# A change to a kernel

A Trainium2 kernel in raw Bass. Each change is traced through the code before it is run; then its result is given, and at the end why.

## The inputs

From the reference program:

~~~python
D_MODEL = 1024
BATCH = 1
SEQ = 512
DEPTH = 2
GRID_W = 64
CTX_LEN = 256
D_FF = 4 * D_MODEL
N_MOD = 6
MLA_HEADS = 8
QK_NOPE = 64
QK_ROPE = 32
QK_DIM = QK_NOPE + QK_ROPE
V_DIM = 64
MLA_WIDTH = MLA_HEADS * V_DIM
Q_LORA = 256
KV_LORA = 128
AXIS_DIM = QK_ROPE // 2
ROPE_THETA = 10000.0
Q_BLOCK = 128
SM_SCALE = 1.0 / math.sqrt(QK_DIM)
CONF_WIDTH = 256
CONF_K = 31
SC_WIDTH = 256
SC_K = 3
MIX_WIDTH = MLA_WIDTH + CONF_WIDTH + SC_WIDTH
Q_END = Q_LORA
KV_START = Q_END
KV_END = KV_START + KV_LORA
ROPE_END = KV_END + QK_ROPE
CONF_END = ROPE_END + 2 * CONF_WIDTH
IN_WIDTH = CONF_END + 3 * SC_WIDTH
EPS = 1e-6
DN_HEADS = 4
DN_DK = 128
DN_DV = 128
DN_CONV = 4
DN_CHUNK = 64
DN_WIDTH = DN_HEADS * DN_DV
POOL_WINDOWS = (2, 4, 8, 16)
POOL_GROUP = 128
POOL_WIDTH = POOL_GROUP * len(POOL_WINDOWS)
SA_HEADS = 4
SA_HEAD_DIM = 128
SA_WIDTH = SA_HEADS * SA_HEAD_DIM
IDX_HEADS = 4
IDX_DIM = 64
TOPK_MAX = 256
NORM_EPS = 1e-6
N_BRANCH = 3
BRANCH_WIDTH = 512
def setup_inputs(seed=0):
    out = dict(first_inputs(seed))
    for name, value in second_inputs(seed + 1).items():
        if name != "x":
            out[name + "_2"] = value
    return out
def setup_inputs(seed=0):
    import zlib
    import numpy as np
    out = dict(_drawn_inputs(seed))
    spreads = {}
    factors = {'g_q': 7.514,
     'conf_dw_b': 5.848,
     'conf_ln_g': 3.876,
     'conf_ln_b': 8.0,
     'norm_g_2': 3.262,
     'gate_b_2': 8.0,
     'dn_onorm_2': 8.0,
     'q_norm_2': 8.0,
     'k_norm_2': 8.0}
    for name, (base, spread) in spreads.items():
        noise = np.random.default_rng([zlib.crc32(name.encode()), seed]).standard_normal(out[name].shape)
        drawn = base * np.exp(spread * noise) if base else spread * noise
        out[name] = jnp.asarray(drawn.astype(out[name].dtype))
    for name, factor in factors.items():
        out[name] = (out[name] * factor).astype(out[name].dtype)
    return out
~~~

## The kernel

This version passes the check below. Parts that the changes do not touch are left out, as marked.

~~~python
import math
from contextlib import ExitStack
import numpy as np
import concourse.bass as bass
from concourse import mybir
L = 2
NH, QD = 8, 96
BIG = 1.0e30
SMALL = -3.0e38
MARK = -3.3e38
SM1 = 1.0 / math.sqrt(96.0)
SM2 = 128.0 ** -0.5
# ... lines 13 to 88 left out
def constants():
# ... lines 90 to 116 left out
    both = np.concatenate([ar, ac], 1)
# ... lines 118 to 127 left out
    def matmul(self, o, l, r, **k):
        COUNT[0] += 2 if l.dtype == mybir.dt.float32 else 1
        return self.e.matmul(o, l, r, **k)
# ... lines 131 to 137 left out
class Engine:
    def __init__(self, eng, sem, chain, task):
        self.eng, self.sem, self.chain, self.seen, self.task = eng, sem, chain, {}, task
    def wait(self, *toks):
        for t in toks:
            if t is None:
                continue
            if isinstance(t, list):
                self.wait(*t)
                continue
            sem, value = t
            if self.seen.get(sem.name, 0) < value:
                self.seen[sem.name] = value
                self.eng.wait_ge(sem.h, value)
    def __call__(self, make, *waits):
        self.wait(*waits)
        if self.chain:
            self.wait(self.last())
# ... lines 156 to 159 left out
    def quiet(self, make, *waits):
        self.wait(*waits)
        make(self.eng)
    def dma(self, make, sem, *waits):
        self.wait(*waits)
# ... lines 165 to 167 left out
    def last(self):
        return (self.sem, self.sem.n) if self.sem.n else None
# ... lines 170 to 202 left out
def program(nc, a_wbig, a_wmod, a_x, a_ctx, a_cv, a_cols1, a_cols2, a_rows2, a_const, a_out, stop=None):
    f32, f32r = mybir.dt.float32, mybir.dt.float32r
    ALU, ACT, AX = mybir.AluOpType, mybir.ActivationFunctionType, mybir.AxisListType
# ... lines 206 to 211 left out
    with ctx:
# ... lines 213 to 218 left out
        def sb(shape, dt=f32, stack=None):
# ... lines 220 to 222 left out
            for e_ in (V, A, G, S):
                e_.wait(*toks)
# ... lines 225 to 227 left out
        V, A, G, P, S = (Engine(e, sem(n), n in ("s_v", "s_a", "s_g"), task) for e, n in ((nc.vector, "s_v"), (nc.scalar, "s_a"), (nc.gpsimd, "s_g"),
                                                        (nc.tensor, "s_p"), (nc.sync, "s_s")))
        P.eng = Px(P.eng)
        X = sb([128, 4, 1024])
# ... lines 232 to 263 left out
        def pair():
            sm = task[0].small
            n = next(n for n in sm if n % 2 == 0 and n + 1 in sm and not busy[n] and not busy[n + 1])
            sm.remove(n)
            sm.remove(n + 1)
            sm += [n, n + 1]
# ... lines 270 to 275 left out
        def bank():
            sm = task[0].small
            n = next(n for n in sm if not busy[n])
            sm.remove(n)
            sm.append(n)
            busy[n] = True
            return BK[n], n, list(bfree[n])
        def free_bank(n, *toks):
            busy[n] = False
            bfree[n] = list(toks)
# ... lines 286 to 293 stand in the diff
                due += ratio
                while left and due >= 1.0:
                    due -= 1.0
                    task[0] = side
                    left = next(other, "end") != "end"
                task[0] = main
            task[0] = side
            side.small, side.spare = list(range(4, 8)), None
            if left:
                run(other)
            task[0] = main
            main.small = [4, 5, 6, 7]
            for k_, v_ in side.lasts.items():
                main.lasts[k_] = max(main.lasts.get(k_, v_), v_, key=lambda t: t[1])
# ... lines 308 to 313 left out
        def load_rest():
            for dst, src in ((XC[:, :, :], a_ctx), (cols2[:, :, :], a_cols2), (rows2[:, :, :], a_rows2),
                             (X[:, :, :], a_x)):
# ... lines 317 to 337 left out
        def release_raw(u, *toks):
            raw_free[u % NR] = list(toks)
            released.add(u)
# ... lines 341 to 345 left out
        def split(u):
# ... lines 347 to 353 left out
            t2 = G(lambda e: e.tensor_tensor(lo, raw, hi.bitcast(f32), ALU.subtract), parts[u], t1, w_free[s])
# ... lines 355 to 362 left out
        fill = {"work": iter(()), "rate": 0.0, "due": 0.0}
        def tick():
            fill["due"] += fill["rate"]
            while fill["due"] >= 1.0:
                fill["due"] -= 1.0
                next(fill["work"], None)
        def start_fill(work, rate):
            fill.update(work=work, rate=rate, due=0.0)
            next(work)
        def gap(n):
            if task[0] is main:
                for _ in range(n):
                    next(fill["work"], None)
        def end_fill():
            run(fill["work"])
            fill["rate"] = 0.0
        later = []
        def defer(f):
            later.append(f)
# ... lines 382 to 384 left out
        def gemm(key, mode, act, T, tiles, w, evac, ready):
# ... lines 386 to 389 left out
            for kh in range(tiles // 2):
# ... lines 391 to 397 left out
                for k in range(2):
                    kk = 2 * kh + k
                    P.wait(t1, t2, ready[kk] if isinstance(ready, dict) else ready)
                    for b in range(nb):
                        if kk == 0:
                            P.wait(gfree[task[0].gb[b]])
                        for n, (wp, ap) in enumerate(((hi3, aH), (hi3, aL), (lo3, aH))):
                            if mode == "TM":
                                lhs, rhs = ap[:, kk, 128 * b:128 * b + 128], wp[:, k, :]
                                out = GB[b][:, 0:w]
                            else:
                                lhs, rhs = wp[:, k, 128 * b:128 * b + 128], ap[:, kk, 0:T]
                                out = GB[b][:, 0:T]
                            first, final = kk == 0 and n == 0, kk == tiles - 1 and n == 2
                            def mm(e, out=out, lhs=lhs, rhs=rhs, first=first, final=final):
                                return e.matmul(out, lhs, rhs, start=first, stop=final)
# ... lines 414 to 427 left out
        def rstd(out, ss, n, inv, eps, *waits):
            t = V(lambda e: e.tensor_scalar(out, ss, inv, eps, ALU.mult, ALU.add), *waits)
            return G(lambda e: e.tensor_tensor(out, out, half[:, 0:n], ALU.pow), t)
        def sumsq(src, junk, out, *waits):
            return A(lambda e: e.activation(junk, src, ACT.Square, accum_out=out), *waits)
        t0 = G(lambda e: e.memset(half[:, :], -0.5))
        for e_ in (V, A, G, P):
            e_.wait(loaded)
        P.wait(t0)
# ... lines 437 to 440 left out
        def fence():
            toks = list(task[0].lasts.values())
            for e_ in (V, A, G, P):
                e_.wait(*toks)
        s_mod = [sem(f"s_mod{n}") for n in range(16)]
        modtok = {}
        def modulation(i, slots, lo, hi):
            sc = scope()
            ring = [sb([128, 8, 128], stack=sc) for _ in range(slots)]
            rows = [sb([2, 128], stack=sc) for _ in range(2)]
            free, used = [None] * slots, [None, None]
            got = {}
            bm = c1("b_mod", i)
            def load(j):
                if j < hi:
                    n = j % slots
                    src = a_wmod[(48 * i + j) * 131072:(48 * i + j + 1) * 131072].rearrange("(p n) -> p n", p=128)
                    dst = ring[n][:, :, :].rearrange("p k n -> p (k n)")
                    got[j] = S.dma(lambda e: e.dma_start(dst, src), s_mod[n], free[n])
            def turn(j, a):
                rw = rows[j % 2]
                B, bn, w0 = bank()
                P.wait(a, w0)
                used[j % 2] = P(lambda e: e.transpose(B[:, 0:2], rw[:, :], ident[0:2, 0:2]))
                t = A(lambda e: e.activation(MODS[i][:, j, :], B[:, 0:2], ACT.Identity, bias=bm[:, j:j + 1]),
                      used[j % 2])
                free_bank(bn, t)
                derived(i, j, t)
            for j in range(lo, lo + slots):
                load(j)
            yield
            for j in range(lo, hi):
                W, rw = ring[j % slots], rows[j % 2]
                B, bn, w0 = bank()
                P.wait(got[j], scv_ready, w0)
                for k in range(8):
                    def mm(e, k=k):
                        return e.matmul(B[0:2, 0:128], SCV[:, k, :], W[:, k, :], start=(k == 0), stop=(k == 7))
                    tok = P(mm) if k == 7 else P.quiet(mm)
                a = A(lambda e: e.activation(rw[:, :], B[0:2, 0:128], ACT.Copy), tok, used[j % 2])
                free_bank(bn, a)
                free[j % slots] = tok
                if j > lo:
                    turn(j - 1, last)
                    load(j - 1 + slots)
                last = a
                yield
            turn(hi - 1, last)
            sc.close()
# ... lines 490 to 500 left out
        def first_modulation():
# ... lines 502 to 505 left out
            got, free = {}, [None] * 16
# ... lines 507 to 514 left out
            for g in range(6):
                B, bn, w0 = bank()
                P.wait(scv_ready, w0)
                for j in range(4 * g, 4 * g + 4):
                    P.wait(got[j])
# ... lines 520 to 529 left out
                P.wait(a, w0)
# ... lines 531 to 540 left out
        def store_split(src, k, dst, tmp_free, *waits):
            h, l = dst
            t1 = V(lambda e: e.tensor_copy(h, src), *waits)
            t2 = G(lambda e: e.tensor_tensor(l, src, h.bitcast(f32), ALU.subtract), t1, *waits)
            return [t1, t2]
        def prep(x, nt, scale, shift, stk, afree):
            T = 128 * nt
            A.wait(afree)
# ... lines 549 to 557 left out
            tm = [sb([128, T], stack=stk) for _ in range(2)]
            xfree, tfree = [None, None], [[], []]
            ready = {}
            for k in range(8):
# ... lines 562 to 566 left out
                P.wait(a, w0)
# ... lines 568 to 577 left out
                else:
                    e1 = A(lambda e: e.activation(f[:, :], B[:, 0:T], ACT.Identity, bias=shift(k),
                                                  scale=scale(k)), tok, tfree[k % 2])
# ... lines 581 to 585 left out
        def row_of(col, stk, *waits):
            row = sb([128, 1024], stack=stk)
            Q, qn, w0 = pair()
            P.wait(w0, *waits)
            P.wait(modtok[0], modtok.get(1))
            for j in range(8):
                tok = P(lambda e: e.matmul(Q[:, 128 * j:128 * j + 128],
                                           col[:, j:j + 1].to_broadcast([128, 128]), ident, start=True, stop=True))
# ... lines 594 to 596 left out
        def residual(x, y, nt, row, trow, stk, ready):
# ... lines 598 to 603 left out
            tr = rstd(r, task[0].st[:, 0:nt], nt, 1.0 / 1024, 1e-6, tk)
            for t in range(nt):
                a = V(lambda e: e.scalar_tensor_tensor(y[:, t, :], y[:, t, :], r[:, t:t + 1], row[:, :],
                                                       ALU.mult, ALU.mult), tr, trow)
                V(lambda e: e.tensor_tensor(x[:, t, :], x[:, t, :], y[:, t, :], ALU.add), a)
        def rotate(dst, p1, p2, co, si, tmp, waits):
            d1, d2 = dst
            ta, tb, tc, td = tmp
            a = V(lambda e: e.tensor_tensor(ta, p1, co, ALU.mult), *waits)
            b = V(lambda e: e.tensor_tensor(tb, p2, si, ALU.mult))
            c = G(lambda e: e.tensor_tensor(tc, p2, co, ALU.mult), *waits)
            d = G(lambda e: e.tensor_tensor(td, p1, si, ALU.mult))
            u = V(lambda e: e.tensor_tensor(d1, ta, tb, ALU.subtract), a, b, c, d)
            return [u, V(lambda e: e.tensor_tensor(d2, tc, td, ALU.add), c, d)]
        def transposes(out, srcs, waits):
            P.wait(*waits)
            for j, (o, s_) in enumerate(zip(out, srcs)):
                f = (lambda e, o=o, s_=s_: e.transpose(o, s_, ident))
                if j < len(srcs) - 1:
                    P.quiet(f)
                else:
                    return P(f)
        def attention1(qtm, ktm, Vb, nk, nt, Z8, stk, finish, aside):
# ... lines 627 to 630 left out
            sm = task[0].st
# ... lines 632 to 636 left out
            def load_head(h, last):
# ... lines 638 to 642 left out
                got, at = [eq], eq
                for k0 in range(0, nk, 4):
# ... lines 645 to 651 left out
                    got.append(at)
                if h < 2:
                    for k0 in range(0, nk, 4):
# ... lines 655 to 659 left out
                        got.append(at)
                free_pair(qn, [at, eq])
                kq[h] = got
            def logits(u):
                h, t = divmod(u, nt)
                b, n, m = h % 2, u % 3, u % 2
                Q, qn, w0 = pair()
                P.wait(w0, kq[h])
                for j in range(2):
                    c0, cn = j * nh, min(nh, nk * 128 - j * nh)
                    tok = P(lambda e: e.matmul(Q[:, 512 * j:512 * j + cn], QT[b][:, 128 * t:128 * t + 128],
                                               KT[b][:, c0:c0 + cn], start=True, stop=True))
                free_h[b] = [tok]
# ... lines 673 to 679 stand in the diff
            def turned(u, job):
                Q, qn, te, rs, ri = job
                n, m = u % 3, u % 2
                tn = V(lambda e: e.reciprocal(ri, rs), te)
                tok = transposes([Q[:, 128 * j:128 * j + 128] for j in range(nk)],
                                 [PP[m][:, 128 * j:128 * j + 128] for j in range(nk)], [te])
                free_p[m] = tok
# ... lines 687 to 691 left out
            def valued(u, job):
# ... lines 693 to 695 left out
                P.wait(ev)
# ... lines 697 to 705 left out
            P.wait(A.last(), V.last(), G.last())
# ... lines 707 to 723 left out
        def mix1(i, s, x, nt, Z8, qtm, ktm, Vb, zT, zsc, last_ctx):
            T = 128 * nt
# ... lines 726 to 735 left out
            yield from gemm("zt", "TM", (AH, AL), T, 8, 416, ev_z, ready)
# ... lines 737 to 740 left out
            for t in range(nt):
                sumsq(z[:, t, 0:256], J[:, :], task[0].st[:, t:t + 1], A.last())
                tk = sumsq(z[:, t, 256:384], J[:, 0:128], task[0].st[:, 4 + t:5 + t], A.last())
# ... lines 744 to 746 left out
            a = rstd(rr[:, 0:nt], task[0].st[:, 0:nt], nt, 1.0 / 256, 1e-6, tk, V.last())
            b = rstd(rr[:, 4:4 + nt], task[0].st[:, 4:4 + nt], nt, 1.0 / 128, 1e-6, tk, V.last())
# ... lines 749 to 754 left out
            for j in range(3):
# ... lines 756 to 761 left out
                zr.append(A(lambda e: e.activation(zT[:, j, 0:T], B[:, 0:T], ACT.Copy, scale=sc), tok))
                free_bank(bn, zr[-1])
            kr = z[:, 0:nt, 384:416]
            if rope:
                kv = kr.rearrange("p t (h a c) -> p t h a c", h=2, a=2)
                tmp = [sb([128, nt, 2, 8], stack=sub) for _ in range(4)]
# ... lines 768 to 773 left out
            if not last_ctx:
# ... lines 775 to 780 left out
                rt = [sb([128, 8, 2, 8], stack=sub2) for _ in range(4)]
                U = sb([128, 2, T + 30], stack=sub2)
                H2 = sb([128, 2, T + 2], stack=sub2)
                for c in range(2):
                    G(lambda e: e.memset(U[:, c, 0:15], 0.0))
                    tz = G(lambda e: e.memset(U[:, c, T + 15:T + 30], 0.0))
# ... lines 787 to 807 left out
                for c in range(2):
                    G(lambda e: e.memset(H2[:, c, 0:1], 0.0))
                    tz = G(lambda e: e.memset(H2[:, c, T + 1:T + 2], 0.0))
# ... lines 811 to 833 left out
            if not last_ctx:
                us = [use("wq"), use("wq")]
                Wq = [RAW[u % NR][:, 0:768].rearrange("p (k n) -> p k n", k=2) for u in us]
                for t in range(nt):
                    Q, qn, w0 = pair()
                    P.wait(parts[us[0]], parts[us[1]], w0, zr)
# ... lines 840 to 857 left out
            for t in range(nt):
                Q, qn, w0 = pair()
                P.wait(parts[u], w0, zr)
# ... lines 861 to 879 left out
            def put(src, c0, t, *waits):
                B, bn, w0 = bank()
                tok = transposes([B[:, 128 * c:128 * c + 128] for c in range(4)],
                                 [src[:, 128 * c:128 * c + 128] for c in range(4)], [w0, *waits])
# ... lines 884 to 926 left out
            def finish(t, o):
                src = at[:, t, :]
                B, bn, w0 = bank()
                ss, rr_ = cst[:, t, 13:14], cst[:, t, 14:15]
# ... lines 931 to 957 left out
        def mlp(i, s, x, nt):
            T = 128 * nt
# ... lines 960 to 967 left out
            for g in range(4):
# ... lines 969 to 979 left out
                for hf in range(2):
                    def ev(b, B, tok, hf=hf, g=g):
# ... lines 982 to 984 left out
                        else:
                            ytok[(b, hf)] = V(lambda e: e.tensor_tensor(y, B[:, :], y, ALU.add), tok, ytok[(b, hf)])
# ... lines 987 to 989 left out
                    bfree = yield from gemm("w2", "TM", (BH, BL), T, 8, 512, ev, done)
# ... lines 991 to 993 left out
        def ln_rows():
            for i in range(L):
                B, bn, w0 = bank()
                P.wait(w0)
                for j, name in enumerate(("conf_ln_g", "conf_ln_b")):
                    for c in range(2):
                        col = c1(name, i)[:, c:c + 1].to_broadcast([128, 128])
# ... lines 1001 to 1004 left out
        def block1():
# ... lines 1006 to 1009 left out
            for e_ in (V, A, G):
                e_.wait((s_in, s_in.n))
            ln_rows()
            for i in range(L):
# ... lines 1014 to 1021 left out
                if i == 0:
# ... lines 1023 to 1026 left out
                    start_fill(modulation(0, 4, 24, 48), 0.2)
# ... lines 1028 to 1035 left out
                        own = scope()
                Z8 = sb([128, 2048], stack=own)
                qtm = sb([128, 4, 768], stack=own)
                zsc = scope()
                zT = sb([128, 3, 512], stack=zsc)
                ready = yield from mix1(i, 0, X, 4, Z8, qtm, ktm, Vb, zT, zsc, False)
                own.close()
                stk.close()
# ... lines 1044 to 1057 stand in the diff
                if stop == f"mlp{i}":
                    return
        def silu_psum(dst, B, tok, *waits):
            a = A(lambda e: e.activation(dst, B, ACT.Tanh, scale=0.5), tok, *waits)
            b = G(lambda e: e.tensor_scalar(dst, dst, 0.5, 0.5, ALU.mult, ALU.add), a)
            return V(lambda e: e.tensor_tensor(dst, B, dst, ALU.mult), b)
        hgb = []
        def gates(i, n, hf, GT, gt, ready, gfree_):
            bt = hgb[i][:, :]
            def ev_g(b, B, tok):
                c = A(lambda e: e.activation(GT[:, b, :], B, ACT.Tanh, scale=0.5,
                                             bias=bt[:, 8 * n + 4 * hf + b:8 * n + 4 * hf + b + 1]), tok,
                      gfree_.get(b))
                gt[b] = G(lambda e: e.tensor_scalar(GT[:, b, :], GT[:, b, :], 0.5, 0.5, ALU.mult, ALU.add), c)
                return [c]
            yield from gemm("gate", "FM", (AH, AL), 512, 8, 512, ev_g, ready)
        def branch(first, hf, GT, gt, M, Y, yready, mt):
            gf = {}
            def ev_b(b, B, tok):
# ... lines 1077 to 1081 left out
                gf[b] = mt[4 * hf + b] = V(lambda e: e.tensor_tensor(m, m, GT[:, b, :], ALU.add), a, mt[4 * hf + b])
# ... lines 1083 to 1085 left out
        def delta_in(i, F, ready):
            sub = scope()
            U = sb([128, 4, 515], stack=sub)
            tz = None
            for c in range(4):
                tz = G(lambda e: e.memset(U[:, c, 0:3], 0.0))
            cw = c2("conv_w_2", i).rearrange("p (c k) -> p c k", c=12)
            ufree = [None] * 4
# ... lines 1094 to 1112 stand in the diff
            flush()
# ... lines 1114 to 1120 stand in the diff
            gc = sb([128, 4, 4], stack=stk)
            ea = sb([128, 4], stack=stk)
            a = A(lambda e: e.activation(be[:, :, :], SM[:, :, 0:4], ACT.Tanh, scale=0.5))
            tbe = V(lambda e: e.tensor_scalar(be[:, :, :], be[:, :, :], 0.5, 0.5, ALU.mult, ALU.add), a)
            t = V(lambda e: e.tensor_tensor(gg[:, :, :], SM[:, :, 4:8],
                                            r2("dt_bias_2", i).unsqueeze(1).to_broadcast([128, 4, 4]), ALU.add))
            t = V(lambda e: e.tensor_scalar(gt[:, :, :], gg[:, :, :], -1.0, None, ALU.mult), t)
# ... lines 1128 to 1131 left out
            t = V(lambda e: e.scalar_tensor_tensor(gg[:, :, :], gg[:, :, :], 0.0, gt[:, :, :], ALU.max, ALU.add), c)
            t = V(lambda e: e.tensor_tensor(gg[:, :, :], gg[:, :, :],
                                            ea[:, :].unsqueeze(1).to_broadcast([128, 4, 4]), ALU.mult), t)
# ... lines 1135 to 1140 left out
            def h4(ap):
                return ap.rearrange("p (h n) -> p h n", h=4)
            def bc(col):
                return col.unsqueeze(2).to_broadcast([128, 4, 128])
            def mask(ap):
                return ap.unsqueeze(1).to_broadcast([128, 4, 128])
            def mm4(o, lhs, rhs, *waits):
                P.wait(*waits)
                for h in range(4):
                    def mm(e, h=h):
                        return e.matmul(o[:, 128 * h:128 * h + 128], lhs[:, h, :], rhs[:, h, :], start=True, stop=True)
                    tok = P(mm) if h == 3 else P.quiet(mm)
                return tok
            def turn4(o, src, *waits):
                return transposes([o[:, 128 * h:128 * h + 128] for h in range(4)], [src[:, h, :] for h in range(4)],
                                  list(waits))
            def rstd_g(out, ss, inv, *waits):
                t = G(lambda e: e.tensor_scalar(out, ss, inv, 1e-6, ALU.mult, ALU.add), *waits)
                return G(lambda e: e.tensor_tensor(out, out, half[:, 0:4], ALU.pow), t)
            St = h4(sb([128, 512], stack=stk)[:, :])
            state = [V(lambda e: e.memset(St, 0.0))]
            lev = con("lev").rearrange("p (s n) -> p s n", s=7)
            turn_of = [0]
            def chunk(n, D, s_):
                cs = slice(128 * n, 128 * n + 128)
                qT, kT, vb = (F[j][:, :, cs] for j in range(3))
                kn, T, Lm, LT, AT, TT, X = (D[j] for j in range(7))
# ... lines 1168 to 1171 left out
                C, b2, w0 = bank()
                tq = turn4(C, qT, w0)
                yield
                a = A(lambda e: e.activation(X, h4(B), ACT.Square), tk, prev)
                a = V(lambda e: e.tensor_reduce(s_[:, 0:4], X, AX.X, ALU.add), a)
                r = rstd_g(s_[:, 4:8], s_[:, 0:4], 1.0, a)
                c = A(lambda e: e.activation(AT, h4(C), ACT.Square), tq)
                c = V(lambda e: e.tensor_reduce(s_[:, 8:12], AT, AX.X, ALU.add), c)
                r2_ = rstd_g(s_[:, 12:16], s_[:, 8:12], 1.0, c)
                r2_ = G(lambda e: e.tensor_scalar(s_[:, 12:16], s_[:, 12:16], SM2, None, ALU.mult), r2_)
                tkn = V(lambda e: e.tensor_tensor(kn, h4(B), bc(s_[:, 4:8]), ALU.mult), r)
                free_bank(b1, tkn)
                tqn = V(lambda e: e.tensor_tensor(AT, h4(C), bc(s_[:, 12:16]), ALU.mult), r2_)
                free_bank(b2, tqn)
                B, b1, w0 = bank()
                P.wait(w0)
                for h in range(4):
                    tk = P(lambda e, h=h: e.matmul(B[:, 128 * h:128 * h + 128],
                                                   gg[:, n, h:h + 1].to_broadcast([128, 128]), con("ut"),
                                                   start=True, stop=True))
                C, b2, w0 = bank()
                tv = turn4(C, vb, w0)
                yield
                tgr = A(lambda e: e.activation(GR, h4(B), ACT.Copy), tk)
                free_bank(b1, tgr)
                tvb = V(lambda e: e.tensor_tensor(vb, h4(C), bc(be[:, n, :]), ALU.mult), tv, tbe)
# ... lines 1198 to 1201 left out
                a = G(lambda e: e.tensor_tensor(s_[:, 20:24], gl, gc[:, n, :], ALU.subtract), tgr, tgc)
# ... lines 1203 to 1206 left out
                C, b2, w0 = bank()
                tq = turn4(C, AT, w0, tqn)
                yield
                tkT = A(lambda e: e.activation(kT, h4(B), ACT.Copy), tk)
                free_bank(b1, tkT)
                tqT = A(lambda e: e.activation(qT, h4(C), ACT.Copy), tq)
                free_bank(b2, tqT)
                a = V(lambda e: e.tensor_tensor(X, mask(con("ml")), GR, ALU.subtract), tgr, tkn)
                a = V(lambda e: e.tensor_tensor(X, X, bc(gc[:, n, :]), ALU.add), a)
                a = A(lambda e: e.activation(X, X, ACT.Exp), a)
                a = V(lambda e: e.tensor_tensor(X, X, bc(be[:, n, :]), ALU.mult), a)
                B, b1, w0 = bank()
                tk = mm4(B, kT, kT, w0, tkT)
                C, b2, w0 = bank()
                tq = mm4(C, kT, qT, w0, tqT)
                yield
                tL = V(lambda e: e.tensor_tensor(Lm, h4(B), X, ALU.mult), tk, a)
                free_bank(b1, tL)
                a = V(lambda e: e.tensor_tensor(X, mask(con("mu")), GR, ALU.add), tL)
                a = V(lambda e: e.tensor_tensor(X, X, bc(gc[:, n, :]), ALU.subtract), a)
                a = A(lambda e: e.activation(X, X, ACT.Exp), a)
# ... lines 1228 to 1230 left out
                tAT = V(lambda e: e.tensor_tensor(AT, h4(C), X, ALU.mult), tq, a)
                free_bank(b2, tAT)
                tLT = A(lambda e: e.activation(LT, h4(B), ACT.Copy), tk)
                free_bank(b1, tLT)
                a = A(lambda e: e.activation(X, GR, ACT.Exp), tAT)
                tqg = V(lambda e: e.tensor_tensor(qT, qT, X, ALU.mult), a, tqT)
                t = V(lambda e: e.tensor_tensor(X, Lm, mask(lev[:, 0, :]), ALU.mult), tqg)
                tT = V(lambda e: e.tensor_tensor(T, mask(ident), X, ALU.subtract), t)
                tke = G(lambda e: e.tensor_tensor(Lm, kn, bc(s_[:, 16:20]), ALU.mult), tbg, tkn, tLT, t)
                B, b1, w0 = bank()
                tk = turn4(B, T, w0, tT)
                yield
                tTT = A(lambda e: e.activation(TT, h4(B), ACT.Copy), tk)
# ... lines 1244 to 1266 stand in the diff
                C, b2, w0 = bank()
                tq = mm4(C, Lm, TT, w0, tke)
                yield
                tu = A(lambda e: e.activation(T, h4(B), ACT.Copy), tk)
                free_bank(b1, tu)
                tw = A(lambda e: e.activation(X, h4(C), ACT.Copy), tq)
                free_bank(b2, tw)
# ... lines 1274 to 1276 left out
                tk = mm4(B, X, St, w0, tw, state[0])
                yield
                tv = V(lambda e: e.tensor_tensor(T, T, h4(B), ALU.subtract), tk, tu)
                free_bank(b1, tv)
                B, b1, w0 = bank()
                P.wait(w0, tqg, tv, tAT)
# ... lines 1283 to 1286 left out
                C, b2, w0 = bank()
                tk = mm4(C, LT, T, w0, tkd)
                yield
                a = V(lambda e: e.tensor_tensor(St, St, bc(s_[:, 24:28]), ALU.mult), to, tgl)
                state[0] = V(lambda e: e.tensor_tensor(St, St, h4(C), ALU.add), a, tk)
                free_bank(b2, state[0])
                turn_of[0] = n + 1
                a = A(lambda e: e.activation(X, h4(B), ACT.Square), to)
                a = V(lambda e: e.tensor_reduce(s_[:, 28:32], X, AX.X, ALU.add), a)
                r = rstd_g(s_[:, 32:36], s_[:, 28:32], 1.0 / 128, a)
                a = V(lambda e: e.tensor_tensor(X, h4(B), bc(s_[:, 32:36]), ALU.mult), r)
                free_bank(b1, a)
                B, b1, w0 = bank()
                tk = turn4(B, X, w0, a)
                yield
                assert len(za) >= 4
                a = V(lambda e: e.scalar_tensor_tensor(SZ[:, :, cs], h4(B), c2("dn_onorm_2", i)[:, 0:1],
                                                       SZ[:, :, cs], ALU.mult, ALU.mult), tk, za[0:4])
                free_bank(b1, a)
                za.append(a)
            def lane(ns):
                D = [h4(sb([128, 512], stack=stk)[:, :]) for _ in range(7)]
# ... lines 1309 to 1316 left out
        def pooling(i, SZ, ready):
# ... lines 1318 to 1321 left out
            for u_ in U2:
                tz = G(lambda e: e.memset(u_[:, 0:16], 0.0))
            pooled = {}
            pcs = con("pc").rearrange("p (g n) -> p g n", g=4)
            def ev(b, B, tok):
                U = U2[0]
                a = A(lambda e: e.activation(U[:, 16:528], B[:, :], ACT.Copy), tok, pooled.get(b - 1))
                src, w, t = U[:, :], 1, [a, tz]
                bufs = [W1, W2]
                for m in range(b + 1):
                    dst = bufs[m % 2]
                    t = V(lambda e, dst=dst, src=src, w=w: e.tensor_tensor(dst[:, 2 * w - 1:528], src[:, 2 * w - 1:528],
                                                                           src[:, w - 1:528 - w], ALU.add), t)
                    src, w = dst[:, :], 2 * w
                o = YT[:, b, :]
                t = V(lambda e, src=src, w=w: e.scalar_tensor_tensor(o[:, 16:512], src[:, 32:528], 1.0 / w,
                                                                     U[:, 32:528], ALU.mult, ALU.subtract), t)
                t1 = V(lambda e, src=src: e.tensor_tensor(o[:, 0:16], src[:, 16:32], pcs[:, b, :], ALU.mult), t)
                pooled[b] = V(lambda e: e.tensor_tensor(o[:, 0:16], o[:, 0:16], U[:, 16:32], ALU.subtract), t1)
# ... lines 1341 to 1343 left out
            def ev_z(b, B, tok):
                zt[b] = silu_psum(SZ[:, b, :], B[:, :], tok)
# ... lines 1346 to 1350 left out
            for b in range(4):
                B, bn, w0 = bank()
                tok = P(lambda e: e.matmul(B, W[:, b, :], YT[:, b, :], start=True, stop=True), parts[u], w0, pooled[b])
                t = V(lambda e: e.scalar_tensor_tensor(SZ[:, b, :], B, ps[:, b:b + 1], SZ[:, b, :],
# ... lines 1355 to 1357 left out
            release_raw(u, tok)
            stk.close()
            return zt
        def sparse_in(i, SM, SZ, KT, QT, VV, IQ, IK, wi, ready, ya):
            sub = scope()
            TMs = [sb([128, 4, 512], stack=sub) for _ in range(2)]
            rt = [sb([128, 5, 64], stack=sub) for _ in range(4)]
# ... lines 1365 to 1391 stand in the diff
                    B, bn, w0 = bank()
                    tk = transposes([B[:, 128 * t:128 * t + 128] for t in range(4)],
                                    [TM[:, t, 128 * h:128 * h + 128] for t in range(4)],
                                    [w0, [rots[key][b] for b in range(4)]])
                    a = A(lambda e: e.activation(dst[:, h, :], B, ACT.Copy), tk)
                    free_bank(bn, a)
            yield from heads("kc", TMs[0], "k_norm_2")
# ... lines 1399 to 1402 left out
            yield from gemm("vc", "TM", (AH, AL), 512, 8, 512, ev_v, ready)
# ... lines 1404 to 1406 left out
            for t in range(4):
                v = SM[:, t, 8:328].rearrange("p (h n) -> p h n", h=5)
                tmp = [x_[:, :, 0:32] for x_ in rt]
                ir = rotate((v[:, :, 0:32], v[:, :, 32:64]), v[:, :, 0:32], v[:, :, 32:64],
                            ric[:, t, :].unsqueeze(1).to_broadcast([128, 5, 32]),
                            ris[:, t, :].unsqueeze(1).to_broadcast([128, 5, 32]), tmp, [V.last(), G.last()])
            V(lambda e: e.tensor_scalar(wi, SM[:, :, 328:332], 1.0 / 16, None, ALU.mult))
            def ev_z(b, B, tok):
                return [silu_psum(SZ[:, b, :], B, tok, ya)]
            yield from gemm("zc", "FM", (AH, AL), 512, 8, 512, ev_z, ready)
            for h in range(5):
                B, bn, w0 = bank()
                tk = transposes([B[0:64, 128 * t:128 * t + 128] for t in range(4)],
                                [SM[:, t, 8 + 64 * h:72 + 64 * h] for t in range(4)], [w0, ir])
# ... lines 1421 to 1424 left out
        def sparse(i, SZ, KT, QT, VV, IQ, IK, wi, out):
            stk = scope()
            fence()
            sm = task[0].st
# ... lines 1429 to 1433 left out
            m8 = sm[:, 40:48]
            rlf, tbs = [None, None], {}
            def select(t):
# ... lines 1437 to 1441 left out
                for h in range(4):
# ... lines 1443 to 1450 left out
                    else:
                        acc = V(lambda e: e.scalar_tensor_tensor(sc[:, 0:nk], q[:, 0:nk], w_, sc[:, 0:nk],
                                                                 ALU.mult, ALU.add), a, acc)
# ... lines 1454 to 1464 left out
            def attend(t):
                nk, bias = 128 * (t + 1), biases[t % 2]
                cs = slice(128 * t, 128 * t + 128)
                for hp in range(2):
# ... lines 1469 to 1474 left out
                    mx, nm, rs, ri = (sm[:, 16 + 2 * j:18 + 2 * j] for j in range(4))
# ... lines 1476 to 1481 left out
                    for j in range(2):
                        te = A(lambda e: e.activation(PP[:, j, 0:nk], PP[:, j, 0:nk], ACT.Exp, bias=nm[:, j:j + 1],
                                                      scale=SM2, accum_out=rs[:, j:j + 1]), a)
# ... lines 1485 to 1495 left out
                    P.wait(w0, e_)
# ... lines 1497 to 1502 left out
                    a = V(lambda e: e.tensor_tensor(O[:, 256 * hp:256 * hp + 256].rearrange("p (h n) -> p h n", h=2),
                                                    B[:, 0:256].rearrange("p (h n) -> p h n", h=2),
                                                    ri.unsqueeze(2).to_broadcast([128, 2, 128]), ALU.mult),
# ... lines 1506 to 1511 left out
                ty = V(lambda e: e.tensor_tensor(SZ[:, :, cs], B.rearrange("p (h n) -> p h n", h=4), SZ[:, :, cs],
# ... lines 1513 to 1526 left out
        def to_branch(SZ, Y, waits):
            return {c: store_split(SZ[:, c, :], c, (Y[0][:, c, :], Y[1][:, c, :]), None, waits) for c in range(4)}
        def block2():
            first.close()
            for i in range(L):
                hgb.append(sb([128, 24]))
                t = V(lambda e: e.tensor_scalar(hgb[i][:, :], c2("gate_b_2", i), 0.5, None, ALU.mult))
                A.wait(t)
            for i in range(L):
# ... lines 1536 to 1538 left out
                SM = sb([128, 4, 332], stack=smc)
                SZ = sb([128, 4, 512], stack=base)
                wi = sb([128, 4, 4], stack=base)
                sub = scope()
                ready = prep(X, 4, lambda k: c2("norm_g_2", i)[:, k:k + 1], None, sub, [])
                def ev_s(b, B, tok):
                    return [A(lambda e: e.activation(SM[:, b, :], B[:, 0:332], ACT.Copy), tok)]
                yield from gemm("sm", "TM", (AH, AL), 512, 8, 332, ev_s, ready)
                sub.close()
                fsc = scope()
                F = [sb([128, 4, 512], stack=fsc) for _ in range(3)]
                yield from delta_in(i, F, ready)
                za, mt = [], {}
                def pool_part():
                    def ev_za(b, B, tok):
                        za.append(silu_psum(SZ[:, b, :], B, tok))
                        return [za[-1]]
                    yield from gemm("za", "FM", (AH, AL), 512, 8, 512, ev_za, ready)
                    sub, zsc = scope(), scope()
                    SZ1 = sb([128, 4, 512], stack=zsc)
                    pt = yield from pooling(i, SZ1, ready)
                    Y = [sb([128, 4, 512], f32r, sub) for _ in range(2)]
                    yr = to_branch(SZ1, Y, list(pt.values()))
                    zsc.close()
                    GT = sb([128, 4, 512], stack=sub)
                    gf = {}
                    for hf in range(2):
                        gt = {}
# ... lines 1567 to 1573 stand in the diff
                yra = to_branch(SZ, YA, za[-1:])
                asc = scope()
                KT, QT, VV = (sb([128, 4, 512], stack=asc) for _ in range(3))
                IQ, IK = sb([64, 4, 512], stack=asc), sb([64, 512], stack=asc)
                yield from sparse_in(i, SM, SZ, KT, QT, VV, IQ, IK, wi[:, :, :], ready, list(yra.values()))
                smc.close()
                yc = []
                g2 = {}
# ... lines 1582 to 1595 left out
                both(gate_part(), sparse(i, SZ, KT, QT, VV, IQ, IK, wi[:, :, :], yc), R2_)
                asc.close()
                Y = [sb([128, 4, 512], f32r, gsc) for _ in range(2)]
                yr = to_branch(SZ, Y, yc)
                for hf in range(2):
                    yield from branch(False, hf, g2[hf][0], g2[hf][1], M, Y, yr, mt)
                mr = {k: store_split(M[:, k, :], k, (AH[:, k, :], AL[:, k, :]), None, mt[k], P.last())
                      for k in range(8)}
                gsc.close()
                for hf in range(2):
                    def ev(b, B, tok):
                        xs = X[:, b, 512 * hf:512 * hf + 512]
                        return [V(lambda e: e.tensor_tensor(xs, xs, B, ALU.add), tok)]
                    yield from gemm("wout", "TM", (AH, AL), 512, 8, 512, ev, mr)
# ... lines 1610 to 1616 stand in the diff
            load_rest()
            for e_ in (V, A, G):
                e_.wait((s_in, s_in.n))
            while state["used"] < next(j for j, u in enumerate(units) if u[0] == "sm"):
                u = state["used"]
                state["used"] += 1
                release_raw(u, parts[u])
        if stop is None or stop[0] in "bl":
            run(block2())
        fence()
        s_out = sem("s_out")
        S.wait(V.last(), A.last(), G.last(), P.last())
        t = S.dma(lambda e: e.dma_start(a_out.rearrange("b (t p) d -> p (b t) d", p=128), X[:, :, :]), s_out)
        S.wait(t)
        for p in s_raw:
            if p.n:
                S.wait((p, p.n))
# ... lines 1634 to 1675 left out
~~~

## The check

Each version is built for the chip and then run in the instruction-level simulator with its race detector on. The run must end, and the outputs must be finite and agree with the reference within bounds. A version can fail by a data race, a semaphore race, a deadlock, NaN or inf, wrong values, a read of memory that it has not written, or a refusal by the build. The simulator fills memory that was never written with NaN and refuses most reads of bytes that still belong to an earlier tile.

## Change 1, to the kernel above

~~~diff
--- before.py
+++ after.py
@@ -286,8 +286,8 @@
         def run(gen):
             for _ in gen:
                 pass
-        def both(gen, other, ratio=1.0):
-            due, left = 0.0, True
+        def both(gen, other, ratio=1.0, late=0):
+            due, left = -ratio * late, True
             main.small = list(main.gb)
             side.lasts = dict(main.lasts)
             for _ in gen:
@@ -673,7 +673,7 @@
                 lg = Q.rearrange("p (a n) -> p a n", a=2)[:, :, 0:nh]
                 mx, nm, rs, ri = (sm[:, 32 + 4 * n + j:33 + 4 * n + j] for j in range(4))
                 a = V(lambda e: e.tensor_reduce(mx, lg, AX.XY, ALU.max), tok, free_s[n])
-                a = G(lambda e: e.tensor_scalar(nm, mx, -SM1, None, ALU.mult), a)
+                a = V(lambda e: e.tensor_scalar(nm, mx, -SM1, None, ALU.mult), a)
                 te = A(lambda e: e.activation(PP[m][:, :].rearrange("p (a n) -> p a n", a=2), lg, ACT.Exp,
                                               bias=nm, scale=SM1, accum_out=rs), a, free_p[m])
                 return Q, qn, te, rs, ri
@@ -1044,14 +1044,15 @@
                 stk = scope()
                 y = sb([128, 4, 1024], stack=stk)
                 row, trow = row_of(GPS[i][:, 0, :, 0], stk)
+                if i == 0:
+                    start_fill(modulation(1, 6, 0, 48), 0.0)
                 yt = yield from project("wo", 4, y, ready)
                 residual(X, y, 4, row, trow, stk, yt)
                 stk.close()
                 if stop == f"mix{i}":
                     return
                 if i == 0:
-                    end_fill()
-                    start_fill(modulation(1, 6, 0, 48), MR)
+                    fill["rate"] = MR
                     yield from mlp(i, 1, XC, 2)
                 yield from mlp(i, 0, X, 4)
                 end_fill()
@@ -1094,19 +1095,23 @@
             tmp, tfree = [sb([128, 512], stack=sub) for _ in range(2)], [None, None]
             for n, key in enumerate(("qa", "ka", "va")):
                 def ev(b, B, tok, n=n):
-                    f = F[n][:, b, :]
                     a = A(lambda e: e.activation(U[:, b, 3:515], B[:, :], ACT.Copy), tok, ufree[b])
-                    defer(lambda: rest(n, b, f, a))
+                    defer(lambda: conv(n, b, a))
+                    if b:
+                        defer(lambda: silu(n, b - 1))
+                    if b == 3:
+                        defer(lambda: silu(n, b))
                     return [a]
-                def rest(n, b, f, a):
-                    w = cw[:, 4 * n + b, :]
+                def conv(n, b, a):
+                    f, w = F[n][:, b, :], cw[:, 4 * n + b, :]
                     t = V(lambda e: e.tensor_scalar(f, U[:, b, 0:512], w[:, 0:1], None, ALU.mult), a, tz)
                     for k in range(1, 4):
                         t = V(lambda e, k=k: e.scalar_tensor_tensor(f, U[:, b, k:k + 512], w[:, k:k + 1], f,
                                                                     ALU.mult, ALU.add), t)
                     ufree[b] = t
-                    q = tmp[b % 2][:, :]
-                    c = A(lambda e: e.activation(q, f, ACT.Tanh, scale=0.5), t, tfree[b % 2])
+                def silu(n, b):
+                    f, q = F[n][:, b, :], tmp[b % 2][:, :]
+                    c = A(lambda e: e.activation(q, f, ACT.Tanh, scale=0.5), ufree[b], tfree[b % 2])
                     t = G(lambda e: e.tensor_scalar(q, q, 0.5, 0.5, ALU.mult, ALU.add), c)
                     tfree[b % 2] = V(lambda e: e.tensor_tensor(f, f, q, ALU.mult), t)
                 yield from gemm(key, "FM", (AH, AL), 512, 8, 512, ev, ready)
@@ -1114,7 +1119,6 @@
             sub.close()
         def delta(i, F, SM, SZ, za):
             stk = scope()
-            fence()
             be = sb([128, 4, 4], stack=stk)
             gg = sb([128, 4, 4], stack=stk)
             gt = sb([128, 4, 4], stack=stk)
@@ -1244,23 +1248,43 @@
                 free_bank(b1, tTT)
                 tx = None
                 for s in range(1, 7):
+                    w = 1 << s
+                    def part(ap, h, odd):
+                        return ap[:, h, :].rearrange("p (g t b) -> p g t b", t=2, b=w)[:, :, odd, :]
+                    def parts4(ap, odd):
+                        return ap.rearrange("p h (g t b) -> p h g t b", t=2, b=w)[:, :, :, odd, :]
+                    def dense(o, h=None):
+                        if h is None:
+                            return o[:, 0:256].rearrange("p (h g b) -> p h g b", h=4, b=w)
+                        return o[:, 64 * h:64 * h + 64].rearrange("p (g b) -> p g b", b=w)
+                    def mmh(o, lhs, rhs, odd, *waits):
+                        P.wait(*waits)
+                        for h in range(4):
+                            def mm(e, h=h):
+                                return e.matmul(dense(o, h), lhs[:, h, :], part(rhs, h, odd), start=True, stop=True)
+                            tok = P(mm) if h == 3 else P.quiet(mm)
+                        return tok
+                    tz = G(lambda e: e.memset(parts4(X, 1), 0.0), tx, tT)
                     B, b1, w0 = bank()
-                    tk = mm4(B, LT, T, w0, tLT, tT)
+                    tk = mmh(B, LT, T, 0, w0, tLT, tT)
                     yield
-                    tX = V(lambda e: e.tensor_tensor(X, h4(B), mask(lev[:, s, :]), ALU.mult), tk, tx)
+                    msk = lev[:, s, :].rearrange("p (g t b) -> p g t b", t=2, b=w)[:, :, 0, :]
+                    tX = V(lambda e: e.tensor_tensor(parts4(X, 0), dense(B),
+                                                     msk.unsqueeze(1).to_broadcast([128, 4, 64 // w, w]), ALU.mult),
+                           tk, tx, tz)
                     free_bank(b1, tX)
                     if s == 6:
                         tkd = G(lambda e: e.tensor_tensor(LT, kn, bc(s_[:, 20:24]), ALU.mult), tdg, tkn, tk)
                     B, b1, w0 = bank()
-                    tx = tk = mm4(B, X, TT, w0, tX, tTT)
+                    tx = tk = mmh(B, X, TT, 1, w0, tX, tTT)
                     if s < 6:
                         C, b2, w0 = bank()
-                        tx = mm4(C, TT, X, w0)
+                        tx = mmh(C, TT, X, 0, w0)
                     yield
-                    tTT = V(lambda e: e.tensor_tensor(TT, TT, h4(B), ALU.subtract), tk, tx)
+                    tTT = V(lambda e: e.tensor_tensor(parts4(TT, 1), parts4(TT, 1), dense(B), ALU.subtract), tk, tx)
                     free_bank(b1, tTT)
                     if s < 6:
-                        tT = V(lambda e: e.tensor_tensor(T, T, h4(C), ALU.subtract), tx)
+                        tT = V(lambda e: e.tensor_tensor(parts4(T, 0), parts4(T, 0), dense(C), ALU.subtract), tx)
                         free_bank(b2, tT)
                 B, b1, w0 = bank()
                 tk = mm4(B, TT, vb, w0, tTT, tvb)
@@ -1365,27 +1389,42 @@
             sq = sb([128, 512], stack=sub)
             sm = task[0].st
             rac, ras = (con(n_).rearrange("p (t n) -> p t n", t=4) for n_ in ("rac", "ras"))
-            rots = {}
+            rots, sqf, rtf = {}, [None] * 5, [None]
             def heads(key, TM, gname):
                 g = r2(gname, i).unsqueeze(1).to_broadcast([128, 4, 128])
                 rot = rots[key] = {}
+                got = {}
                 def ev(b, B, tok):
                     a = A(lambda e: e.activation(TM[:, b, :], B, ACT.Copy), tok)
-                    defer(lambda: rest(b, a))
+                    defer(lambda: squares(b, a))
+                    if b:
+                        defer(lambda: scaled(b - 1))
+                        defer(lambda: rotated(b - 1))
+                    if b == 3:
+                        defer(lambda: scaled(b))
+                        defer(lambda: rotated(b))
                     return [a]
-                def rest(b, a):
-                    a = A(lambda e: e.activation(sq[:, :], TM[:, b, :], ACT.Square), a, V.last())
-                    a = V(lambda e: e.tensor_reduce(sm[:, 0:4], sq[:, :].rearrange("p (h n) -> p h n", h=4), AX.X,
-                                                    ALU.add), a)
-                    r = rstd(sm[:, 8:12], sm[:, 0:4], 4, 1.0 / 128, 1e-6, a)
+                def squares(b, a):
+                    ss, rr_ = sm[:, 4 * b:4 * b + 4], sm[:, 16 + 4 * b:20 + 4 * b]
+                    a = A(lambda e: e.activation(sq[:, :], TM[:, b, :], ACT.Square), a, sqf[0])
+                    a = V(lambda e: e.tensor_reduce(ss, sq[:, :].rearrange("p (h n) -> p h n", h=4), AX.X, ALU.add),
+                          a)
+                    sqf[0] = a
+                    got[b] = rstd(rr_, ss, 4, 1.0 / 128, 1e-6, a, sqf[1 + b])
+                def scaled(b):
                     tm = TM[:, b, :].rearrange("p (h n) -> p h n", h=4)
-                    f = V(lambda e: e.tensor_tensor(tm, tm,
-                                                    sm[:, 8:12].unsqueeze(2).to_broadcast([128, 4, 128]), ALU.mult), r)
-                    a = V(lambda e: e.tensor_tensor(tm, tm, g, ALU.mult), f)
+                    rr_ = sm[:, 16 + 4 * b:20 + 4 * b]
+                    a = V(lambda e: e.tensor_tensor(tm, tm, rr_.unsqueeze(2).to_broadcast([128, 4, 128]), ALU.mult),
+                          got[b])
+                    sqf[1 + b] = a
+                    got[b] = V(lambda e: e.tensor_tensor(tm, tm, g, ALU.mult), a)
+                def rotated(b):
+                    tm = TM[:, b, :].rearrange("p (h n) -> p h n", h=4)
                     co = rac[:, b, :].unsqueeze(1).to_broadcast([128, 4, 64])
                     si = ras[:, b, :].unsqueeze(1).to_broadcast([128, 4, 64])
                     rot[b] = rotate((tm[:, :, 0:64], tm[:, :, 64:128]), tm[:, :, 0:64], tm[:, :, 64:128], co, si,
-                                    [x_[:, 0:4, :] for x_ in rt], [a, V.last(), G.last()])
+                                    [x_[:, 0:4, :] for x_ in rt], [got[b], rtf[0]])
+                    rtf[0] = rot[b]
                 yield from gemm(key, "TM", (AH, AL), 512, 8, 512, ev, ready)
             def turn_heads(key, TM, dst):
                 for h in range(4):
@@ -1567,7 +1606,7 @@
                         yield from gates(i, 1, hf, GT, gt, ready, gf)
                         gf = yield from branch(True, hf, GT, gt, M, Y, yr, mt)
                     sub.close()
-                both(pool_part(), delta(i, F, SM, SZ, za), R1)
+                both(pool_part(), delta(i, F, SM, SZ, za), R1, LATE)
                 fsc.close()
                 ysc = scope()
                 YA = [sb([128, 4, 512], f32r, ysc) for _ in range(2)]
@@ -1610,7 +1649,7 @@
                 base.close()
                 if stop == f"l{i}":
                     return
-        R1, R2_, MR = 1.0, 0.6, 0.1
+        R1, R2_, MR, LATE = 0.6, 0.6, 0.1, 8
         if stop != "b2only":
             run(block1())
         else:
~~~

### Trace

1. Hunks in order.
- `both` gains `late`, and `due` starts at `-ratio*late`.
- attention1: `nm` moves from G to V (`st` columns 33+4n).
- block1: `start_fill(modulation(1, 6, 0, 48), 0.0)` now precedes `project("wo")`. `end_fill()` is replaced by a rate change. Touches the ring (6 x 4 KiB), `rows`, and `s_mod[0..5]`.
- delta_in: `rest` is split into `conv` and `silu`, with silu one b behind (`U`, `F`, `tmp`, `ufree`, `tfree`).
- delta: `fence()` is removed.
- chunk levels 1..6: half-width matmuls, strided updates of `X`, `T`, `TT`, and a G memset of `X`.
- sparse_in heads: split into squares, scaled, rotated; `sm` columns 0:16 and 16:32; `sq`, `rt`.
- `both(..., R1, LATE)`, with R1 0.6 and LATE 8.

2. `both`: with 0.6 and 8, `due` starts at -4.8. After main trips 1 to 8 it is 0.0, and trip 10 gives 1.2, the first side step. If `left` stays True to the end of main, `run(other)` finishes delta. `assert len(za) >= 4` is met later than before relative to main, so it only gets easier. `LATE` is bound before `run(block2())`.

3. attention1: reduce (V) writes `mx`, and V's chain makes `nm` wait for it. `te` on A waits for the new V token. Was the old A reader of `nm` (three units back) finished? `reciprocal(ri, rs)` on V waits that `te`, and the reduce also waits `free_s[n]`. Closed by the V queue and its chain.

4. block1 fill. Can replacing the work drop `modulation(0, 4, 24, 48)` before it is exhausted? It has 24 yields after the first, so 25 calls finish it. It starts at rate 0.2 ahead of `mix1` on `X`. MR 0.1 for 48 steps over the mlp gemms suggests about one tick per two banks, roughly 16 per four-bank gemm. Then 125 ticks are about eight gemms, more than the one `wo` projection and the one mix in between hold (72), but the `gap` calls add further steps. The tick line and lines 1028 to 1035 are left out, so completion is likely but not shown. If it were dropped, the mlp's modulation would be unwritten.

5. The new generator's first `next` allocates and issues six loads with `free[n]` None. Each earlier transfer on `s_mod[n]` is waited by P through `got[j]`. The allocation helper makes S wait on tokens (`for e_ in (V, A, G, S)`); its exact moment is left out. `row_of` is issued before it, so the `modtok` reads are unchanged. Space: 24 KiB + 1 KiB beside `y` 16 KiB and `row` 4 KiB, with `Z8`, `qtm`, `zT` already closed. No total can be formed. Scopes already close out of order under `both`, so `stk.close()` before the ring's close is not new in kind.

6. delta_in order of deferred work: conv0, conv1, silu0, conv2, silu1, conv3, silu2, silu3. Does `silu` read the right `ufree[b]`? conv(n,b) set it earlier, and conv(n+1,b) is appended only after silu(n,3). The A tanh waits `ufree[b]`; `q` reuse waits `tfree[b%2]`, whose V op follows the G writer and reads `q`. V's write of `f` waits G, which waited A, the other reader. `n`, `b`, `a` are bound by the call of `ev`. The U overwrite waits `ufree[b]`, provided the deferred list drains in between; that drain is left out, and the final `flush()` is printed.

7. The removed fence: which waits went? A's first tanh reads `SM` written by A, ordered by A's chain. V's `tbe` waits `a`, a later A token than every `ev_s`, so V's read of `SM[:, :, 4:8]` is covered. PE is the doubtful one: `tq = turn4(C, qT, w0)` names no wait for the V writes of `F`. `gg` is also read by PE in chunk with only `w0`, and `gc` is a cumulative sum over partitions built in lines 1135 to 1140. A PE matmul of `gg` there would have to wait the V token of the last `gg` write. That token is later on V than all of `flush()`'s silus, and V's chain makes it cover them. The exact line is left out; the dependency points to closure. Freed bytes from `sub.close()` have their own waits for V, A, G, S.

8. Level algebra. `B = LT^T T = L T`, masked to odd-block rows and even-block columns. For s=1, w=2: g=32, `part` picks 64 columns, and `dense(o, h)` is 64h to 64h+64, so 256 fp32 in all, within one bank. s=3: w=8, g=8. s=6: w=64, g=1. Shapes are [128,4,g,w] on both sides, and `msk` broadcasts to [128,4,64//w,w].
T is block diagonal in w blocks, so `T X` has odd rows and even columns. Its transpose `X^T TT` is nonzero only in odd columns: `mmh(B, X, TT, 1)` into `parts4(TT, 1)` is right. `TT^T X` has even columns: `mmh(C, TT, X, 0)` into `parts4(T, 0)` is right.

9. X's odd columns feed `lhs[:, h, :]` in full, so they must be zero. The memset `tz` runs per level for the new w, waiting `tx` and `tT`. At s=1 `tT` follows V's use of X. At s=2 `tx` is the C matmul token; the Trainium skill's TensorE page says matmuls complete in program order, so it covers B's read too. `tX` waits `tz`, and PE waits `tX`. After s=6, A's write of X waits `tq`, a later PE token. The TT update waits `tx`, covering C's lhs read.

10. Operands: partition plus three free dims on tensor_tensor. The rope path already uses [p, t, h, c] slices that cannot be merged. Only one input of each is PSUM. G's memset is on SBUF. The matmul output is contiguous, start=True with no open accumulation group beside it, and only the written 256 columns are read.

11. heads: `ss` and `rr_` are disjoint per b, and 32 columns fit below `sm[:, 40:48]` used elsewhere. `sq`: A waits `sqf[0]`, the V reduce that reads it. `scaled` waits `got[b]`, the G pow. V's write of `tm` follows the reduce, which waited A's read. `rt` temps `tc`, `td`: G waits `rtf[0]`, the list holding V's last read of them; `ta`, `tb` stay on V. The in-place d1 write waits c and d, G's reads. The next key's `rr_` overwrite is on V after V waited the old G pow. `rots[key][b]` is filled by the deferred work before turning, given a full drain.

12. Longer overlap of delta with pool_part may raise the live space or fragment it; no total can be formed from the printed lines.

13. Weighing: no printed line shows a fault. The riskiest new access is PE's read of `F` without the fence, closed by the V token behind `gg` if the left-out matmul waits it. Next is the possibly unfinished modulation of block 0 (NaN or unwritten read), then space. The reduced matmuls hold algebraically, and `tz` with `tX` closes the zero half. The forecast is a pass.

Verdict before the run: it passes the check (chance of passing: 77 in 100).

### Result

The version passed the check.

## Why change 1 passed

A near version read memory that it had not written, or went out of bounds:

~~~text
RuntimeError: Attempt to read data for sbuf tensor t213_20480 (id: 218) accessed memory that's potentially conflicting with
  - t193_16872 (line 225, 
~~~

From that version to this one:

~~~diff
--- before.py
+++ after.py
@@ -1097,11 +1097,11 @@
                 def ev(b, B, tok, n=n):
                     a = A(lambda e: e.activation(U[:, b, 3:515], B[:, :], ACT.Copy), tok, ufree[b])
-                    defer(lambda: conv(b, a))
+                    defer(lambda: conv(n, b, a))
                     if b:
-                        defer(lambda: silu(b - 1))
+                        defer(lambda: silu(n, b - 1))
                     if b == 3:
-                        defer(lambda: silu(b))
+                        defer(lambda: silu(n, b))
                     return [a]
-                def conv(b, a, n=n):
+                def conv(n, b, a):
                     f, w = F[n][:, b, :], cw[:, 4 * n + b, :]
                     t = V(lambda e: e.tensor_scalar(f, U[:, b, 0:512], w[:, 0:1], None, ALU.mult), a, tz)
@@ -1110,5 +1110,5 @@
                                                                     ALU.mult, ALU.add), t)
                     ufree[b] = t
-                def silu(b, n=n):
+                def silu(n, b):
                     f, q = F[n][:, b, :], tmp[b % 2][:, :]
                     c = A(lambda e: e.activation(q, f, ACT.Tanh, scale=0.5), ufree[b], tfree[b % 2])
~~~

The place that could most easily break is the deferred work in `delta_in`. `defer` stores a lambda that runs later, possibly after the `for n, key in enumerate(("qa", "ka", "va"))` loop has redefined `conv` and `silu`. The lambda finds those names when it runs.

In the near version `n` was a default of the helpers: `def silu(b, n=n)`, called as `silu(b - 1)`. An entry queued for "qa" but run under "ka" therefore got `n` 1 and worked on `F[1]`. `conv` writes its `f` before reading it, but `silu` reads `f` first. A `silu` that lands on `F[1][:, b, :]` before that key's `conv` reads bytes nobody has written under that tile. The message, a read of one SBUF tensor conflicting with another allocated by the helper, fits this. That the first is an `F` tile and the other its earlier owner is likely, not named.

The passing version binds `n` in `def ev(b, B, tok, n=n)` and passes it, as in `silu(n, b - 1)`. A redefined helper is then the same code with the right index. The kernel before the change was protected by `defer(lambda: rest(n, b, f, a))`. The deciding rule, late lookup of a closure's names, comes from the code (Python); the refused read comes from the message. That the list is not fully drained between two keys is inferred, since the drain is left out.

The trace in hindsight. The forecast was right. Step 6 decided it: "`n`, `b`, `a` are bound by the call of `ev`". It did not spell out that the helpers are redefined per key, which is what the near version tripped on.

The recount agrees: first side step at trip 10, 25 calls for the old fill, 24 KiB plus 1 KiB of ring and rows, 256 columns per half-width product.

Steps 4, 5, 6, 7, 11 and 12 rested partly on left-out lines: the tick, the allocator, the drain, the `gg` matmul, the space total. The pass settles, for the simulator, the doubts about unfinished modulation, space and the removed `fence()`; what a chip would do there is not run.

To carry over. When work is deferred across iterations of a Python loop, check that each stored lambda carries its loop index as an argument; a default on a helper that the loop redefines gives the later iteration's value.
